# A change to a kernel

A Trainium2 kernel in Tile for eight cores. Each change is traced through the code before it is run; then its result is given, and at the end why.

## The inputs

From the reference program:

~~~python
D_MODEL = 1024
BATCH = 1
SEQ = 1024
DEPTH = 2
PLE_DIM = 256
N_HEADS_DIFF = 4
DIFF_HEAD_DIM = 128
DIFF_HALF = DIFF_HEAD_DIM // 2
N_HEADS_FOX = 4
FOX_HEAD_DIM = 128
DIFF_W = N_HEADS_DIFF * DIFF_HEAD_DIM
FOX_W = N_HEADS_FOX * FOX_HEAD_DIM
MIX_W_EVEN = DIFF_W + FOX_W
EVEN_IN = 3 * DIFF_W + 3 * FOX_W + N_HEADS_FOX
Q_BLOCK = 128
GLA_HEADS = 4
GLA_DK = (D_MODEL // 2) // GLA_HEADS
GLA_DV = D_MODEL // GLA_HEADS
GLA_LOWRANK = 16
GLA_GATE_NORM = 16.0
GLA_CHUNK = 64
MIX_W_ODD = GLA_HEADS * GLA_DV
ODD_IN = 2 * GLA_HEADS * GLA_DK + 2 * GLA_HEADS * GLA_DV + GLA_LOWRANK
D_FF = 4 * D_MODEL
EPS = 1e-6
N_EVEN = (DEPTH + 1) // 2
N_ODD = DEPTH // 2
kernel_name = "hybrid_diff_fox_gla_trunk"
_drawn_inputs = setup_float32
def setup_float32(seed: int = 0) -> dict:
    key = jax.random.key(0)
    ks = jax.random.split(key, 32)
    def nrm(k, shape, scale):
        return jax.random.normal(k, shape, jnp.float32) * scale
    def gain(k, shape):
        return 1.0 + 0.02 * jax.random.normal(k, shape, jnp.float32)
    return {
        "x": nrm(ks[0], (BATCH, SEQ, D_MODEL), 1.0),
        "p": nrm(ks[1], (DEPTH, BATCH, SEQ, PLE_DIM), 1.0),
        "norm_mix": gain(ks[2], (DEPTH, D_MODEL)),
        "norm_mlp": gain(ks[3], (DEPTH, D_MODEL)),
        "norm_ple": gain(ks[4], (DEPTH, D_MODEL)),
        "norm_final": gain(ks[5], (D_MODEL,)),
        "even_w_in": nrm(ks[6], (N_EVEN, D_MODEL, EVEN_IN), D_MODEL ** -0.5),
        "even_b_f": jax.random.uniform(ks[7], (N_EVEN, N_HEADS_FOX), jnp.float32, 1.0, 4.0),
        "lam_q1": nrm(ks[8], (N_EVEN, DIFF_HALF), 0.1),
        "lam_k1": nrm(ks[9], (N_EVEN, DIFF_HALF), 0.1),
        "lam_q2": nrm(ks[10], (N_EVEN, DIFF_HALF), 0.1),
        "lam_k2": nrm(ks[11], (N_EVEN, DIFF_HALF), 0.1),
        "diff_subln": gain(ks[12], (N_EVEN, DIFF_HEAD_DIM)),
        "even_w_o": nrm(ks[13], (N_EVEN, MIX_W_EVEN, D_MODEL), MIX_W_EVEN ** -0.5),
        "odd_w_in": nrm(ks[14], (N_ODD, D_MODEL, ODD_IN), D_MODEL ** -0.5),
        "odd_w_gk": nrm(ks[15], (N_ODD, GLA_LOWRANK, GLA_HEADS * GLA_DK), GLA_LOWRANK ** -0.5),
        "odd_b_gk": nrm(ks[16], (N_ODD, GLA_HEADS * GLA_DK), 0.1),
        "gla_onorm": gain(ks[17], (N_ODD, GLA_DV)),
        "odd_w_o": nrm(ks[18], (N_ODD, MIX_W_ODD, D_MODEL), MIX_W_ODD ** -0.5),
        "w_up": nrm(ks[19], (DEPTH, D_MODEL, D_FF), D_MODEL ** -0.5),
        "w_down": nrm(ks[20], (DEPTH, D_FF, D_MODEL), D_FF ** -0.5),
        "w_ple_gate": nrm(ks[21], (DEPTH, D_MODEL, D_MODEL), D_MODEL ** -0.5),
        "w_ple_proj": nrm(ks[22], (DEPTH, PLE_DIM, D_MODEL), PLE_DIM ** -0.5),
    }
def setup_float32(seed=0):
    import zlib
    import numpy as np
    out = dict(_drawn_inputs(seed))
    spreads = {}
    factors = {'norm_ple': 49.634,
     'norm_final': 7.282,
     'lam_k1': 8.0,
     'lam_q2': 8.0,
     'diff_subln': 5.114,
     'odd_b_gk': 3.101,
     'gla_onorm': 30.901,
     'norm_mlp': 2.786}
    for name, (base, spread) in spreads.items():
        noise = np.random.default_rng([zlib.crc32(name.encode()), seed]).standard_normal(out[name].shape)
        drawn = base * np.exp(spread * noise) if base else spread * noise
        out[name] = __import__('jax').numpy.asarray(drawn.astype(out[name].dtype))
    for name, factor in factors.items():
        out[name] = (out[name] * factor).astype(out[name].dtype)
    return out
def setup_inputs():
    return {k: jnp.asarray(v).astype(jnp.bfloat16) for k, v in setup_float32(0).items()}
~~~

## The kernel

This version passes the check below.

~~~python
import ml_dtypes
import numpy as np
import concourse.bass as bass
from concourse import mybir
from concourse.libnrt import PhysicalAddress, get_dma_mask_from_physical
from concourse.replica_groups import logical_to_physical_core_id
BF = mybir.dt.bfloat16
F32 = mybir.dt.float32
ACT = mybir.ActivationFunctionType
ALU = mybir.AluOpType
AX = mybir.AxisListType
GROUPS = [list(range(8))]
EPS = 1e-6
D = 1024
W_BUFS = 28
W_DEPTH = 3
NSUB = 4
SUB = 128 // NSUB
CLAMP = 16.0 * 80.0
ECAP = float(np.exp(80.0))
def input_shard_spec():
    return {}
def _tables():
    cols = np.zeros((8, 128, 16), np.float32)
    for r in range(8):
        if r < 4:
            cols[r, :, 0] = 64 ** -0.5
            cols[r, :64, 1] = 1.0
            cols[r, :, 3] = 1.0
        else:
            cols[r, :, 0] = 128 ** -0.5
            cols[r, :, 1] = 1.0
            cols[r, :, 2] = -1.0
        cols[r, :, 12] = 1.0 - cols[r, :, 3]
        cols[r, :, 13] = -0.5 * cols[r, :, 3]
        cols[r, :, 4:4 + r] = 1.0
    p = np.arange(128)
    f32c = np.zeros((128, 256), np.float32)
    f32c[:, :128] = (p[:, None] <= p[None, :])
    f32c[:, 128:] = np.eye(128)
    bfc = np.zeros((128, 384), np.float32)
    bfc[:, 0:128] = np.eye(128)
    bfc[:, 128:256] = np.where(p[None, :] <= p[:, None], 0.0, -1e30)
    bfc[:, 256:384] = (p[:, None] <= p[None, :])
    return cols.reshape(1024, 16), f32c, bfc.astype(ml_dtypes.bfloat16)
def bc(ap, axis, n):
    shape = list(ap.shape)
    shape[axis] = n
    return ap.broadcast_to(shape)
def kernel(tc, ins, outs):
    nc = tc.nc
    out = outs[0]
    tcols, tf32, tbf = _tables()
    d_cols = nc.inline_tensor(tcols, name="tcols")
    d_f32 = nc.inline_tensor(tf32, name="tf32")
    d_bf = nc.inline_tensor(tbf, name="tbf")
    pid = nc.sync.partition_id()
    sync = mybir.DependencyInfo(mybir.DependencyClass.Sync, mybir.DependencyReason.DATA)
    nosync = mybir.DependencyInfo(mybir.DependencyClass.NoSync, mybir.DependencyReason.DATA)
    with (
        tc.sbuf_pool(name="const", bufs=1) as cp,
        tc.sbuf_pool(name="act", bufs=1) as ap,
        tc.sbuf_pool(name="wts", bufs=W_BUFS) as wpool,
        tc.psum_pool(name="psB", bufs=4) as psB,
    ):
        pspX = tc.psum_pool(name="psX", bufs=2)
        psX = pspX.__enter__()
        pspS = tc.psum_pool(name="psS", bufs=2)
        psS = pspS.__enter__()
        def xps(name, shape=None, dt=F32):
            return psX.tile(shape or [128, 512], dt, name=name, tag="X")
        def sps(name):
            return psS.tile([128, 512], F32, name=name, tag="S")
        def ps(name, shape=None, dt=F32):
            return psB.tile(shape or [128, 512], dt, name=name, tag="B")
        cbf = cp.tile([128, 384], BF, name="cbf")
        cf = cp.tile([128, 256], F32, name="cf")
        cc_ = cp.tile([128, 16], F32, name="ccols")
        ident = cbf[:, 0:128]
        maskneg = cbf[:, 128:256]
        mask01 = cbf[:, 256:384]
        utri = cf[:, 0:128]
        identf = cf[:, 128:256]
        stA = tc.sbuf_pool(name="stageA", bufs=1)
        sa = stA.__enter__()
        qT1 = sa.tile([128, D], BF, name="qT1")
        qf = sa.tile([128, D], BF, name="qf")
        kT = sa.tile([128, D], BF, name="kT")
        vv = sa.tile([128, 8, 128], BF, name="vv")
        cB = sa.tile([128, 8, 128], F32, name="cB")
        stI = tc.sbuf_pool(name="stageI", bufs=1)
        si_ = stI.__enter__()
        xs = {}
        wq = si_.tile([128, 8, 128], BF, name="wq")
        wk = si_.tile([128, 8, 128], BF, name="wk")
        wv = si_.tile([128, 8, 129], BF, name="wv")
        win = ins["even_w_in"]
        qoff = pid * 128 + (pid // 4) * 1024
        def wcols(off, n):
            return win[0, :, bass.ds(off, n)].rearrange("(kt p) c -> p kt c", p=128)
        x = ins["x"]
        def ldx(i):
            xs[i] = si_.tile([128, D], BF, name="xs", tag="xs", bufs=4)
            nc.sync.dma_start(out=xs[i][:], in_=x[0, i * 128:(i + 1) * 128, :])
        nc.sync.dma_start(out=cbf[:], in_=d_bf[:, :])
        for i in range(4):
            ldx(i)
        nc.sync.dma_start(out=wv[:, :, 0:128], in_=wcols(qoff + 1024, 128))
        nc.sync.dma_start(out=wv[:, :, 128:129], in_=wcols(pid % 4 + 3072, 1), allow_slow_non_contiguous=True)
        nc.sync.dma_start(out=cc_[:], in_=d_cols[bass.ds(pid * 128, 128), :])
        nc.sync.dma_start(out=cf[:], in_=d_f32[:, :])
        nc.sync.dma_start(out=wq[:], in_=wcols(qoff, 128))
        nc.sync.dma_start(out=wk[:], in_=wcols(qoff + 512, 128))
        gl_rows = cp.tile([48, 128], BF, name="gl_rows")
        for i, n in enumerate(("norm_mix", "norm_mlp", "norm_ple")):
            nc.scalar.dma_start(out=gl_rows[i * 16:(i + 1) * 16, :], in_=ins[n][:, :].rearrange("l (k p) -> (l k) p", p=128))
        neghalf = cp.tile([128, 8], F32, name="neghalf")
        nc.gpsimd.memset(neghalf[:], -0.5)
        epst = cp.tile([128, 1], F32, name="epst")
        nc.gpsimd.memset(epst[:], EPS)
        onesf = cp.tile([128, 512], F32, name="onesf")
        nc.gpsimd.memset(onesf[:], 1.0)
        hist = []
        holds = {}
        def wload(src, shape):
            t = wpool.tile([128, 2048], BF, name="w", tag="w")
            n = 1
            for s in shape:
                n *= s
            v = t[:, :n]
            if len(shape) == 2:
                v = v.rearrange("p (a b) -> p a b", a=shape[0])
            d = nc.sync.dma_start(out=v, in_=src)
            if len(hist) >= W_DEPTH:
                tc.add_manual_dep(d.ins, hist[-W_DEPTH].ins.name, sync, reason="depth")
            if len(hist) in holds:
                tc.add_manual_dep(d.ins, holds[len(hist)], sync, reason="keep the queue clear for an exchange")
            hist.append(d)
            return v
        def load_rows(w, c0, cn, nch=4):
            return [wload(w[i * 256:(i + 1) * 256, c0:c0 + cn].rearrange("(kt p) f -> p kt f", p=128), [2, cn]) for i in range(nch)]
        gains = cp.tile([128, 48], F32, name="gains")
        def preload(name):
            tc.keep_in_program_order(nc.scalar.preload_act_table_set(name))
        preload("natural_log_exp_and_others")
        ssq = cp.tile([128, 8], F32, name="ssq")
        rst = cp.tile([128, 8], F32, name="rst")
        junk2 = si_.tile([128, D], BF, name="junk2")
        junk = si_.tile([128, D], BF, name="junk")
        xTh = {}
        man = tc.manual_schedule(engines={mybir.EngineType.PE, mybir.EngineType.DVE, mybir.EngineType.Activation})
        man.__enter__()
        wz = si_.tile([128, 512], BF, name="wz")
        nc.vector.memset(wz[:], 0.0)
        pwarm = xps("pwarm")
        def warm(n):
            for i in range(n):
                nc.tensor.matmul(pwarm[:], wz[:, 0:128], wz[:], start=True, stop=True)
        warm(7)
        rBk = si_.tile([128, 512], F32, name="rBk")
        dgx = si_.tile([128, 4, 128], F32, name="dgx")
        flc = cp.tile([128, 8], F32, name="flc")
        pvs = {}
        def sqx(i):
            nc.scalar.activation(junk[:], xs[i][:], ACT.Square, accum_out=ssq[:, i:i + 1])
        def load_T(i):
            if i % 4 == 0:
                xTh[i // 4] = si_.tile([128, 8, 512], BF, name="xT", tag="xT", bufs=1)
            for half in range(2):
                pt = ps("pxt", [128, 4, 128], BF)
                for j in range(4):
                    kt = half * 4 + j
                    nc.tensor.transpose(pt[:, j, :], xs[i][:, kt * 128:(kt + 1) * 128], ident)
                copy = nc.scalar.copy if i > 3 and half == 1 else nc.vector.tensor_copy
                copy(xTh[i // 4][:, half * 4:(half + 1) * 4, (i % 4) * 128:(i % 4 + 1) * 128], pt[:])
        def rstd_x(hh):
            rcols = slice(hh * 4, hh * 4 + 4)
            nc.scalar.activation(rst[:, rcols], ssq[:, rcols], ACT.Ln, scale=1.0 / D, bias=epst[:])
            nc.scalar.activation(rst[:, rcols], rst[:, rcols], ACT.Exp, scale=-0.5)
        def v_mm(hh):
            for b2 in range(2):
                pv = pvs[hh, b2] = (ps if hh == 0 else xps)("pv", [128, 2, 256])
                for j in range(2):
                    for kt in range(8):
                        nc.tensor.matmul(pv[:, j, 0:129], xTh[hh][:, kt, (b2 * 2 + j) * 128:(b2 * 2 + j + 1) * 128], wv[:, kt, :], start=(kt == 0), stop=(kt == 7))
        def v_evac(hh):
            for b2 in range(2):
                pv = pvs[hh, b2]
                rb = hh * 4 + b2 * 2
                nc.vector.tensor_tensor(out=flc[:, rb:rb + 2].unsqueeze(2), in0=pv[:, :, 128:129], in1=rst[:, rb:rb + 2].unsqueeze(2), op=ALU.mult)
                for j in range(2):
                    nc.scalar.activation(vv[:, rb + j, :], pv[:, j, 0:128], ACT.Copy, scale=rst[:, rb + j:rb + j + 1])
        def rdiag(hh):
            eng = nc.gpsimd if hh else nc.vector
            for j in range(4):
                eng.tensor_scalar(out=dgx[:, j, :], in0=identf, scalar1=rst[:, hh * 4 + j:hh * 4 + j + 1], scalar2=None, op0=ALU.mult)
        def rbcast(hh):
            prb = (ps if hh == 0 else xps)("prb")
            for j in range(4):
                nc.tensor.matmul(prb[:, j * 128:(j + 1) * 128], onesf[:, 0:128], dgx[:, j, :], start=True, stop=True)
            nc.scalar.copy(rBk[:], prb[:])
        def proj_qk(hh, w_):
            cs = slice(hh * 512, (hh + 1) * 512)
            p_ = (sps if hh == 0 else xps)("pqk")
            for kt in range(8):
                nc.tensor.matmul(p_[:], w_[:, kt, :], xTh[hh][:, kt, :], start=(kt == 0), stop=(kt == 7))
            return p_
        def evac_q(hh, p_):
            cs = slice(hh * 512, (hh + 1) * 512)
            nc.vector.scalar_tensor_tensor(out=qf[:, cs], in0=p_[:], scalar=cc_[:, 0:1], in1=rBk[:], op0=ALU.mult, op1=ALU.mult)
            nc.scalar.activation(qT1[:, cs], qf[:, cs], ACT.Copy, scale=cc_[:, 1:2])
        def evac_k(hh, p_):
            cs = slice(hh * 512, (hh + 1) * 512)
            nc.vector.tensor_tensor(out=kT[:, cs], in0=p_[:], in1=rBk[:], op=ALU.mult)
        def sq_dve(i):
            nc.vector.tensor_tensor_reduce(out=junk2[:], in0=xs[i][:], in1=xs[i][:], scale=1.0, scalar=0.0, op0=ALU.mult, op1=ALU.add, accum_out=ssq[:, i:i + 1])
        def fold(w_, n_, eng):
            eng.tensor_tensor(out=w_[:], in0=w_[:], in1=bc(gains[:, 0:8].unsqueeze(2), 2, n_), op=ALU.mult)
        utris = cp.tile([128, 128], F32, name="utris")
        nones = cp.tile([128, 128], F32, name="nones")
        nc.gpsimd.tensor_scalar(out=utris[:], in0=utri, scalar1=cc_[:, 2:3], scalar2=None, op0=ALU.mult)
        nc.gpsimd.tensor_scalar(out=nones[:], in0=onesf[:, 0:128], scalar1=cc_[:, 2:3], scalar2=None, op0=ALU.mult)
        for i in range(4):
            load_T(i)
            sqx(i)
            if i == 2:
                pg = ps("pg", [128, 48], BF)
                nc.tensor.transpose(pg[:], gl_rows[:], ident[0:48, 0:48])
                nc.vector.tensor_copy(gains[:], pg[:])
        warm(10)
        for i in range(4, 8):
            ldx(i)
        bfc = cp.tile([128, 1], BF, name="bfcol")
        nc.sync.dma_start(out=bfc[:], in_=bc(ins["even_b_f"][0:1, bass.ds(pid % 4, 1)], 0, 128))
        lamt = cp.tile([128, 4, 64], BF, name="lamt")
        for i, n in enumerate(("lam_q1", "lam_k1", "lam_q2", "lam_k2")):
            nc.sync.dma_start(out=lamt[:, i, :], in_=bc(ins[n][0:1, :], 0, 128))
        gsub = cp.tile([128, 128], BF, name="gsub")
        nc.sync.dma_start(out=gsub[:], in_=bc(ins["diff_subln"][0:1, :], 0, 128))
        gon = cp.tile([128, 256], BF, name="gon")
        nc.sync.dma_start(out=gon[:], in_=bc(ins["gla_onorm"][0:1, :], 0, 128))
        gfin = cp.tile([128, D], BF, name="gfin")
        wgk = cp.tile([17, 512], BF, name="wgk")
        nc.sync.dma_start(out=wgk[0:16, :], in_=ins["odd_w_gk"][0, :, :])
        nc.sync.dma_start(out=wgk[16:17, :], in_=ins["odd_b_gk"][0:1, :])
        xr = ap.tile([128, D], BF, name="xr")
        nc.sync.dma_start(out=xr[:], in_=x[0, bass.ds(pid * 128, 128), :])
        prow = [ap.tile([128, 256], BF, name=f"prow{i}") for i in range(2)]
        for i in range(2):
            nc.sync.dma_start(out=prow[i][:], in_=ins["p"][i, 0, bass.ds(pid * 128, 128), :])
        gs = cp.tile([128, 128], F32, name="gs")
        nc.gpsimd.tensor_scalar(out=gs[:], in0=gsub[:], scalar1=0.8, scalar2=cc_[:, 3:4], op0=ALU.mult, op1=ALU.mult)
        nc.gpsimd.tensor_scalar(out=gs[:], in0=gs[:], scalar1=cc_[:, 12:13], scalar2=None, op0=ALU.add)
        bff = cp.tile([128, 1], F32, name="bff")
        nc.gpsimd.tensor_copy(bff[:], bfc[:])
        rstd_x(0)
        fold(wv, 129, nc.vector)
        rdiag(0)
        fold(wq, 128, nc.vector)
        fold(wk, 128, nc.gpsimd)
        f1 = cp.tile([128, 8], F32, name="f1")
        f0 = cp.tile([128, 8], F32, name="f0")
        f2 = cp.tile([128, 9], F32, name="f2")
        fex = cp.tile([128, 8], F32, name="fex")
        coff = cp.tile([128, 8], F32, name="coff")
        nc.gpsimd.memset(f2[:], 0.0)
        cBf = cB[:].rearrange("p a b -> p (a b)")
        def f_pre(hh):
            c = slice(hh * 4, hh * 4 + 4)
            nc.vector.tensor_scalar(out=f0[:, c], in0=flc[:, c], scalar1=bff[:], scalar2=None, op0=ALU.add)
            nc.scalar.activation(f1[:, c], f0[:, c], ACT.Abs)
            nc.scalar.activation(f1[:, c], f1[:, c], ACT.Exp, scale=-1.0)
            nc.scalar.activation(f1[:, c], f1[:, c], ACT.Ln, bias=1.0)
        def f_scan(hh):
            c = slice(hh * 4, hh * 4 + 4)
            nc.vector.scalar_tensor_tensor(out=f2[:, hh * 4 + 1:hh * 4 + 5], in0=f0[:, c], scalar=0.0, in1=f1[:, c], op0=ALU.min, op1=ALU.subtract)
            nc.vector.tensor_tensor_scan(out=fex[:, c], data0=onesf[:, 0:4], data1=f2[:, c], initial=fex[:, 3:4] if hh else 0.0, op0=ALU.mult, op1=ALU.add)
        def f_mm(hh):
            pc = ps("pc", [128, 4])
            nc.tensor.matmul(pc[:], nones[:], fex[:, hh * 4:hh * 4 + 4], start=True, stop=True)
            pcb = ps("pcb", [128, 4, 128])
            for j in range(4):
                kb = hh * 4 + j
                nc.tensor.matmul(pcb[:, j, :], bc(f2[:, kb + 1:kb + 2], 1, 128), utris[:], start=True, stop=True)
            nc.scalar.copy(coff[:, hh * 4:hh * 4 + 4], pc[:])
            nc.vector.tensor_tensor(out=cB[:, hh * 4:hh * 4 + 4, :], in0=pcb[:], in1=bc(coff[:, hh * 4:hh * 4 + 4].unsqueeze(2), 2, 128), op=ALU.add)
        v_mm(0)
        v_evac(0)
        rbcast(0)
        sqx(4)
        f_pre(0)
        pq = proj_qk(0, wq)
        evac_q(0, pq)
        f_scan(0)
        sq_dve(5)
        pk = proj_qk(0, wk)
        evac_k(0, pk)
        sqx(6)
        f_mm(0)
        sqx(7)
        osend = ap.tile([128, 8, 128], BF, name="osend")
        orecv = ap.tile([128, 8, 128], BF, name="orecv")
        stB = tc.sbuf_pool(name="stageB", bufs=4)
        sb = stB.__enter__()
        order = (3, 2, 7, 6, 5, 4, 1, 0)
        T = [dict() for _ in order]
        def S(t, si):
            qb = order[t]
            cols = (qb + 1) * 128
            s = T[t]["s", si] = sps("s") if t < 2 else psA.tile([128, 1024], F32, name="s", tag="A")
            lo = 64 * si
            qt = qf if si else qT1
            for h0 in range(0, cols, 512):
                w = min(512, cols - h0)
                last = h0 + w == cols
                nc.tensor.matmul(s[:, h0:h0 + w], qt[lo:128, qb * 128:(qb + 1) * 128], kT[lo:128, h0:h0 + w], start=True, stop=not last, skip_group_check=True)
                if last:
                    nc.tensor.matmul(s[:, qb * 128:cols], ident, maskneg, start=False, stop=True, skip_group_check=True)
        def ttr(t, si):
            cols = (order[t] + 1) * 128
            s = T[t]["s", si]
            if si:
                T[t]["sm"] = sb.tile([128, 2], F32, name="sm")
            nm = sb.tile([128, 1], F32, name=f"nm{si}")
            e = T[t]["e", si] = sb.tile([128, D], BF, name=f"e{si}", bufs=3)
            u = sb.tile([128, D], F32, name="sneg", tag="sneg", bufs=3)
            nc.vector.tensor_tensor_reduce(out=u[:, 0:cols], in0=s[:, 0:cols], in1=cBf[:, 0:cols], scale=-1.0, scalar=3e38, op0=ALU.add, op1=ALU.min, accum_out=nm[:])
            nc.scalar.activation(e[:, 0:cols], u[:, 0:cols], ACT.Exp, bias=nm[:], scale=-1.0, accum_out=T[t]["sm"][:, si:si + 1])
        def recips(t):
            ri = T[t]["ri"] = sb.tile([128, 2], F32, name="ri")
            nc.vector.reciprocal(ri[:], T[t]["sm"][:])
        def ratio(t):
            rr = T[t]["rr"] = sb.tile([128, 1], F32, name="rr")
            eng = nc.gpsimd if 0 < t < 6 else nc.vector
            eng.tensor_scalar(out=rr[:], in0=T[t]["ri"][:, 1:2], scalar1=T[t]["sm"][:, 0:1], scalar2=nlam[:], op0=ALU.mult, op1=ALU.mult)
        def diag(t):
            dg = T[t]["dg"] = sb.tile([128, 128], BF, name="dg")
            eng = nc.gpsimd if 0 < t < 6 else nc.vector
            eng.tensor_scalar(out=dg[:], in0=ident, scalar1=T[t]["rr"][:], scalar2=None, op0=ALU.mult)
        def W(t):
            nk = order[t] + 1
            e0, e1, dg = T[t]["e", 0], T[t]["e", 1], T[t]["dg"]
            T[t]["wT"] = sb.tile([128, 8, 128], BF, name="wT", bufs=3)
            for k0 in range(0, nk, 4):
                pw = T[t]["pw", k0] = ps("pw", [128, 4, 128])
                for j in range(min(4, nk - k0)):
                    kb = k0 + j
                    nc.tensor.matmul(pw[:, j, :], e0[:, kb * 128:(kb + 1) * 128], ident, start=True, stop=False)
                    nc.tensor.matmul(pw[:, j, :], e1[:, kb * 128:(kb + 1) * 128], dg[:], start=False, stop=True)
        def wcopy(t, k0):
            nk = order[t] + 1
            if k0 < nk:
                kn = min(4, nk - k0)
                (nc.vector.tensor_copy if k0 == 0 else nc.scalar.copy)(T[t]["wT"][:, k0:k0 + kn, :], T[t]["pw", k0][:, 0:kn, :])
        def V(t):
            nk = order[t] + 1
            po = T[t]["po"] = ps("po", [128, 128])
            for kb in range(nk):
                nc.tensor.matmul(po[:], T[t]["wT"][:, kb, :], vv[:, kb, :], start=(kb == 0), stop=(kb == nk - 1))
            osq = T[t]["osq"] = sb.tile([128, 1], F32, name="osq")
        def onorm(t):
            po, osq = T[t]["po"], T[t]["osq"]
            oj = sb.tile([128, 128], F32, name="oj", bufs=1)
            nc.scalar.activation(oj[:], po[:], ACT.Square, scale=T[t]["ri"][:, 0:1], accum_out=osq[:])
            if t < 6:
                nc.gpsimd.tensor_scalar(out=osq[:], in0=osq[:], scalar1=1.0 / 128, scalar2=EPS, op0=ALU.mult, op1=ALU.add)
                nc.gpsimd.tensor_tensor(out=osq[:], in0=osq[:], in1=cc_[:, 13:14], op=ALU.pow)
                nc.gpsimd.tensor_tensor(out=osq[:], in0=osq[:], in1=T[t]["ri"][:, 0:1], op=ALU.mult)
            else:
                nc.scalar.activation(osq[:], osq[:], ACT.Ln, scale=1.0 / 128, bias=epst[:])
                nc.scalar.activation(osq[:], osq[:], ACT.Exp, scale=cc_[:, 13:14])
        def omul(t):
            if t >= 6:
                nc.vector.tensor_mul(T[t]["osq"][:], T[t]["osq"][:], T[t]["ri"][:, 0:1])
        def oscale(t):
            ob = T[t]["ob"] = sb.tile([128, 128], BF, name="ob")
            nc.vector.scalar_tensor_tensor(out=ob[:], in0=T[t]["po"][:], scalar=T[t]["osq"][:], in1=gs[:], op0=ALU.mult, op1=ALU.mult)
        def flip(t):
            pt = T[t]["pot"] = ps("pot", [128, 128], BF)
            nc.tensor.transpose(pt[:], T[t]["ob"][:], ident)
        def flipcopy(t):
            last = nc.vector.tensor_copy(osend[:, order[t], :], T[t]["pot"][:])
            if t == 7:
                holds[24] = last.ins.name
        S(0, 1)
        S(0, 0)
        rstd_x(1)
        rdiag(1)
        load_T(4)
        load_T(5)
        ttr(0, 1)
        load_T(6)
        load_T(7)
        ttr(0, 0)
        lt = cp.tile([128, 2, 64], F32, name="lt")
        ls = cp.tile([128, 2], F32, name="ls")
        lam4 = lamt[:].rearrange("p (a b) f -> p a b f", b=2)
        nc.vector.tensor_mul(lt[:], lam4[:, :, 0, :], lam4[:, :, 1, :])
        nc.vector.reduce_sum(ls[:], lt[:], axis=AX.X)
        le = cp.tile([128, 2], F32, name="le")
        nc.scalar.activation(le[:], ls[:], ACT.Exp)
        lam = cp.tile([128, 1], F32, name="lam")
        nc.gpsimd.tensor_sub(lam[:], le[:, 0:1], le[:, 1:2])
        nc.gpsimd.tensor_scalar(out=lam[:], in0=lam[:], scalar1=0.2, scalar2=cc_[:, 3:4], op0=ALU.add, op1=ALU.mult)
        nlam = cp.tile([128, 1], F32, name="nlam")
        nc.gpsimd.tensor_scalar(out=nlam[:], in0=lam[:], scalar1=-1.0, scalar2=None, op0=ALU.mult)
        v_mm(1)
        S(1, 1)
        S(1, 0)
        v_evac(1)
        f_pre(1)
        rbcast(1)
        recips(0)
        ratio(0)
        f_scan(1)
        diag(0)
        f_mm(1)
        pk = proj_qk(1, wk)
        ttr(1, 1)
        ttr(1, 0)
        evac_k(1, pk)
        pq = proj_qk(1, wq)
        evac_q(1, pq)
        W(0)
        pspS.__exit__(None, None, None)
        pspX.__exit__(None, None, None)
        pspA = tc.psum_pool(name="psA", bufs=2)
        psA = pspA.__enter__()
        S(2, 1)
        S(2, 0)
        for t in range(2, 12):
            def at(f, d, *args):
                if 0 <= t - d < 8:
                    f(t - d, *args)
            at(onorm, 3)
            at(ttr, 0, 1)
            at(wcopy, 2, 4)
            at(S, -1, 1)
            at(recips, 1)
            at(wcopy, 2, 0)
            at(V, 2)
            at(ttr, 0, 0)
            at(S, -1, 0)
            at(ratio, 1)
            at(omul, 3)
            at(flipcopy, 4)
            at(diag, 1)
            at(W, 1)
            at(oscale, 3)
            at(flip, 3)
        man.__exit__(None, None, None)
        with tc.collective(replica_groups=GROUPS, shared_outs=[orecv[:]], sems=1) as cc:
            (recv,) = cc.sems
            inc = cc.remote_dma_broadcast_einops(orecv[:], osend[:], remote_sem=recv, rearrange="R p S f -> S p R f")
            cc.wait_inc(recv, inc, acquire=[orecv[:]])
        stB.__exit__(None, None, None)
        stI.__exit__(None, None, None)
        stA.__exit__(None, None, None)
        ENG = {mybir.EngineType.PE, mybir.EngineType.DVE, mybir.EngineType.Activation}
        pspA.__exit__(None, None, None)
        pspC = tc.psum_pool(name="psC", bufs=4)
        psC = pspC.__enter__()
        def cps(name):
            return psC.tile([128, 512], F32, name=name, tag="C")
        man = tc.manual_schedule(engines=ENG)
        man.__enter__()
        stC = tc.sbuf_pool(name="stageC", bufs=1)
        sc = stC.__enter__()
        h = sc.tile([128, D], F32, name="h")
        hT = sc.tile([128, 8, 128], BF, name="hT")
        uT = sc.tile([128, 32, 128], BF, name="uT")
        pp = sc.tile([128, D], F32, name="pp")
        pT = sc.tile([128, 2, 128], BF, name="pT")
        jk = sc.tile([128, D], BF, name="jk")
        sq2 = sc.tile([128, 3], F32, name="sq2")
        sqa = sc.tile([128, 1], F32, name="sqa")
        rs = sc.tile([128, 1], F32, name="rs")
        rsh = sc.tile([128, 1], F32, name="rsh")
        rs2 = sc.tile([128, 1], F32, name="rs2")
        gate = sc.tile([128, D], F32, name="gate")
        ub = tc.sbuf_pool(name="ub", bufs=2)
        ubp = ub.__enter__()
        HF = [slice(0, 512), slice(512, 1024)]
        QS = [slice(0, 256), slice(256, 512)]
        wzero = sc.tile([128, 512], BF, name="wzero")
        nc.gpsimd.memset(wzero[:], 0.0)
        def sqp(i):
            c0, n = PIECES[i]
            nc.scalar.activation(jk[:, c0:c0 + n], h[:, c0:c0 + n], ACT.Square, scale=1.0 / 32, accum_out=sq2[:, i:i + 1])
        def rstd_a():
            nc.gpsimd.tensor_scalar(out=sqa[:], in0=sq2[:, 0:1], scalar1=sq2[:, 1:2], scalar2=EPS, op0=ALU.add, op1=ALU.add)
        def rstd_b():
            nc.gpsimd.tensor_tensor(out=rs[:], in0=sq2[:, 2:3], in1=sqa[:], op=ALU.add)
            nc.gpsimd.tensor_tensor(out=rs[:], in0=rs[:], in1=neghalf[:, 0:1], op=ALU.pow)
        def flip_h(q, gcol):
            pt = ps("ptr", [128, 2, 128], F32)
            for j in range(2):
                kt = q * 2 + j
                nc.tensor.transpose(pt[:, j, :], h[:, kt * 128:(kt + 1) * 128], identf)
            for j in range(2):
                kt = q * 2 + j
                g = gains[:, gcol + kt:gcol + kt + 1]
                if j == 0 and q < 3:
                    nc.scalar.activation(hT[:, kt, :], pt[:, j, :], ACT.Copy, scale=g)
                else:
                    nc.vector.tensor_scalar(out=hT[:, kt, :], in0=pt[:, j, :], scalar1=g, scalar2=None, op0=ALU.mult)
        def enter_block(gcol, early=None, fill=(0, 0, 0)):
            sqp(0)
            flip_h(0, gcol)
            flip_h(1, gcol)
            warm(fill[0])
            sqp(1)
            rstd_a()
            flip_h(2, gcol)
            warm(fill[1])
            if early is not None:
                early()
            sqp(2)
            rstd_b()
            flip_h(3, gcol)
            warm(fill[2])
        def warm(n):
            if n:
                pwm = ps("pwm")
                for i in range(n):
                    nc.tensor.matmul(pwm[:], ident, wzero[:], start=True, stop=True)
        def proj_seq(lhs, wch, ys, hf):
            for kt in range(8):
                nc.tensor.matmul(ys[hf], lhs[:, kt, :], wch[kt // 2][:, kt % 2, HF[hf]], start=(kt == 0), stop=(kt == 7))
        PIECES = [(0, 512), (512, 256), (768, 256)]
        def three(name):
            return [cps(name + str(i))[:, 0:n] for i, (c0, n) in enumerate(PIECES)]
        def mlp(l):
            wup, wdn = ins["w_up"], ins["w_down"]
            enter_block(16 + 8 * l)
            nc.gpsimd.tensor_tensor(out=rs2[:], in0=rs[:], in1=rs[:], op=ALU.mult)
            y = three("y")
            dws = {}
            def up(g):
                ws = [wload(wup[l, :, (g * 2 + i) * 256:(g * 2 + i + 1) * 256].rearrange("(kt p) f -> p kt f", p=128), [8, 256]) for i in range(2)]
                pu = ps("pu", [128, 4, 128])
                for kq in range(4 if g == 0 else 1):
                    for j in range(4):
                        for kt in (range(kq * 2, kq * 2 + 2) if g == 0 else range(8)):
                            nc.tensor.matmul(pu[:, j, :], ws[j // 2][:, kt, (j % 2) * 128:(j % 2) * 128 + 128], hT[:, kt, :], start=(kt == 0 and j == 0), stop=(kt == 7), skip_group_check=True)
                r = ubp.tile([128, 4, 128], F32, name="r")
                nc.scalar.activation(r[:], pu[:], ACT.Relu)
                nc.vector.tensor_mul(uT[:, g * 4:g * 4 + 4, :], r[:], r[:])
            def down(g, hfs):
                if g not in dws:
                    dws[g] = [wload(wdn[l, (g * 2 + i) * 256:(g * 2 + i + 1) * 256, :].rearrange("(kt p) f -> p kt f", p=128), [2, 1024]) for i in range(2)]
                for i in hfs:
                    c0, n = PIECES[i]
                    for j in range(4):
                        ft = g * 4 + j
                        nc.tensor.matmul(y[i], uT[:, ft, :], dws[g][j // 2][:, j % 2, c0:c0 + n], start=(ft == 0), stop=(ft == 31))
            def fin(i):
                c0, n = PIECES[i]
                cs = slice(c0, c0 + n)
                nc.vector.scalar_tensor_tensor(out=h[:, cs], in0=y[i], scalar=rs2[:], in1=h[:, cs], op0=ALU.mult, op1=ALU.add)
            up(0)
            for g in range(1, 8):
                up(g)
                down(g - 1, (0, 1, 2) if g < 7 else (0,))
            down(7, (0,))
            fin(0)
            for i in (1, 2):
                down(6, (i,))
                down(7, (i,))
                fin(i)
        pw = {}
        def ple_a(l):
            pw[l] = wload(ins["w_ple_proj"][l].rearrange("(kt p) f -> p kt f", p=128), [2, 1024])
            pt = ps("ppt", [128, 2, 128], BF)
            for j in range(2):
                nc.tensor.transpose(pt[:, j, :], prow[l][:, j * 128:(j + 1) * 128], ident)
            nc.scalar.copy(pT[:], pt[:])
        def ple_b(l, hf):
            pj = pw[l, hf] = ps("ppj")
            for j in range(2):
                nc.tensor.matmul(pj[:], pT[:, j, :], pw[l][:, j, HF[hf]], start=(j == 0), stop=(j == 1))
        def ple_c(l, hfs=(0, 1)):
            for hf in hfs:
                nc.scalar.activation(pp[:, HF[hf]], pw[l, hf][:], ACT.Copy, scale=0.5)
        def ple(l):
            wch = load_rows(ins["w_ple_gate"][l], 0, 1024)
            z = three("z")
            def zmm(i, kts):
                c0, n = PIECES[i]
                for kt in kts:
                    nc.tensor.matmul(z[i], hT[:, kt, :], wch[kt // 2][:, kt % 2, c0:c0 + n], start=(kt == 0), stop=(kt == 7))
            enter_block(32 + 8 * l, lambda: zmm(0, range(2)))
            nc.gpsimd.tensor_scalar(out=rsh[:], in0=rs[:], scalar1=0.5, scalar2=None, op0=ALU.mult)
            zmm(0, range(2, 6))
            zmm(1, range(4))
            zmm(0, range(6, 8))
            zmm(1, range(4, 8))
            zmm(2, range(8))
            for q4 in range(4):
                cs = slice(q4 * 256, (q4 + 1) * 256)
                zq = z[0][:, q4 * 256:q4 * 256 + 256] if q4 < 2 else z[q4 - 1]
                nc.scalar.activation(gate[:, cs], zq, ACT.Tanh, scale=rsh[:])
                nc.vector.scalar_tensor_tensor(out=gate[:, cs], in0=gate[:, cs], scalar=1.0, in1=pp[:, cs], op0=ALU.add, op1=ALU.mult)
                (nc.gpsimd if q4 < 2 else nc.vector).tensor_tensor(out=h[:, cs], in0=h[:, cs], in1=gate[:, cs], op=ALU.add)
        nc.sync.dma_start(out=gfin[:], in_=bc(ins["norm_final"][:].unsqueeze(0), 0, 128))
        preload("exp_and_others")
        ple_a(0)
        warm(2)
        for hf in range(2):
            ple_b(0, hf)
        ple_c(0)
        warm(2)
        wo = load_rows(ins["even_w_o"][0], 0, 1024)
        y = three("yo")
        for i, (c0, n) in enumerate(PIECES):
            cs = slice(c0, c0 + n)
            for kt in range(8):
                nc.tensor.matmul(y[i], orecv[:, kt, :], wo[kt // 2][:, kt % 2, cs], start=(kt == 0), stop=(kt == 7))
            nc.vector.tensor_add(h[:, cs], y[i], xr[:, cs])
        mlp(0)
        ple(0)
        wi = ins["odd_w_in"][0]
        stG = tc.sbuf_pool(name="stageG", bufs=1)
        sg = stG.__enter__()
        wgl = sg.tile([128, 8, 16], BF, name="wgl")
        nc.sync.dma_start(out=wgl[:], in_=wi[:, 3072:3088].rearrange("(kt p) c -> p kt c", p=128))
        glr = sg.tile([128, 16], BF, name="glr")
        glT = sg.tile([17, 128], BF, name="glT")
        nc.gpsimd.memset(glT[:], 1.0)
        kk = [sg.tile([128, 4, 128], BF, name=f"kd{s}") for s in range(NSUB)]
        for s in range(NSUB - 1):
            nc.gpsimd.memset(kk[s][:, :, (s + 1) * SUB:128], 0.0)
        g1 = sg.tile([128, 4, 128], F32, name="g1")
        Bc = sg.tile([128, 4, 128], F32, name="Bc")
        eBL = sg.tile([128, 4], F32, name="eBL")
        BL16 = sg.tile([128, 4], F32, name="BL16")
        mid16 = sg.tile([128, 4, NSUB], F32, name="mid16")
        tmp = sg.tile([128, 4, 128], F32, name="tmpE")
        kvs = sg.tile([128, 8, 65], F32, name="kvs")
        kvr = sg.tile([128, 8, 65], F32, name="kvr")
        kvsb = kvs[:].bitcast(BF)
        kvrb = kvr[:].bitcast(BF)
        pfs = sg.tile([128, 8, 128], BF, name="pfs")
        pfr = sg.tile([128, 8, 128], BF, name="pfr")
        stt = sg.tile([128, 5, 128], F32, name="stt")
        nc.gpsimd.memset(pfs[:, 0, :], 0.0)
        Eq = g1
        qd = sg.tile([128, 4, 128], BF, name="qd")
        aT = sg.tile([128, 4, 128], BF, name="aT")
        eb = tmp
        qe = sg.tile([128, 4, 128], BF, name="qe")
        gsb = sg.tile([128, D], F32, name="gsb")
        rs2h = sg.tile([128, 1], F32, name="rs2h")
        v1 = uT[:, 0:8, :].rearrange("p a b -> p (a b)")
        og = uT[:, 16:24, :].rearrange("p a b -> p (a b)")
        kt_b = uT[:, 24:28, :]
        kn_ = uT[:, 28:32, :]
        wvc = load_rows(wi, 1024, 1024)
        def wqk_load(c0):
            return [wload(wi[:, c0 + b2 * 256:c0 + (b2 + 1) * 256].rearrange("(kt p) f -> p kt f", p=128), [8, 256]) for b2 in range(2)]
        wk_ = wqk_load(512)
        wq_ = wqk_load(0)
        wgc = load_rows(wi, 2048, 1024)
        vps = [cps(f"pvv{i}")[:] for i in range(2)]
        def v0(kts):
            for kt in kts:
                nc.tensor.matmul(vps[0], hT[:, kt, :], wvc[kt // 2][:, kt % 2, HF[0]], start=(kt == 0), stop=(kt == 7))
        def qk_mm(w, pqk, b2, js=(0, 1), kts=range(8)):
            for j in js:
                for kt in kts:
                    nc.tensor.matmul(pqk[:, b2 * 2 + j, :], w[b2][:, kt, j * 128:(j + 1) * 128], hT[:, kt, :], start=(kt == 0), stop=(kt == 7))
        enter_block(8, lambda: v0(range(2)), fill=(2, 1, 0))
        preload("natural_log_exp_and_others")
        nc.gpsimd.tensor_tensor(out=rs2[:], in0=rs[:], in1=rs[:], op=ALU.mult)
        nc.gpsimd.tensor_scalar(out=rsh[:], in0=rs[:], scalar1=0.5, scalar2=None, op0=ALU.mult)
        nc.gpsimd.tensor_scalar(out=rs2h[:], in0=rs2[:], scalar1=0.5, scalar2=None, op0=ALU.mult)
        v0(range(2, 6))
        pgl = ps("pgl", [128, 16])
        for kt in range(8):
            nc.tensor.matmul(pgl[:], hT[:, kt, :], wgl[:, kt, :], start=(kt == 0), stop=(kt == 7))
        v0(range(6, 8))
        nc.vector.tensor_scalar(out=glr[:], in0=pgl[:], scalar1=rs[:], scalar2=None, op0=ALU.mult)
        nc.scalar.activation(v1[:, HF[0]], vps[0], ACT.Copy, scale=rs2[:])
        pgt = ps("pgt", [16, 128], BF)
        nc.tensor.transpose(pgt[:], glr[:], ident)
        nc.vector.tensor_copy(glT[0:16, :], pgt[:])
        pk1 = cps("pk1")[:].rearrange("p (a b) -> p a b", a=4)
        qk_mm(wk_, pk1, 0, (0,), range(4))
        pxs = [ps(f"px{b2}", [128, 2, 128]) for b2 in range(2)]
        for hd in range(4):
            nc.tensor.matmul(pxs[hd // 2][:, hd % 2, :], wgk[:, hd * 128:(hd + 1) * 128], glT[:], start=True, stop=True)
        qk_mm(wk_, pk1, 0, (0,), range(4, 8))
        qk_mm(wk_, pk1, 0, (1,))
        qk_mm(wk_, pk1, 1)
        proj_seq(hT, wvc, vps, 1)
        H2 = [slice(0, 2), slice(2, 4)]
        def g_act(b2):
            hs = H2[b2]
            nc.scalar.activation(g1[:, hs], pxs[b2][:], ACT.Abs)
            nc.scalar.activation(g1[:, hs], g1[:, hs], ACT.Exp, scale=-1.0)
            nc.scalar.activation(g1[:, hs], g1[:, hs], ACT.Ln, bias=1.0)
        def g_scan(b2):
            hs = H2[b2]
            nc.vector.scalar_tensor_tensor(out=g1[:, hs], in0=pxs[b2][:], scalar=0.0, in1=g1[:, hs], op0=ALU.min, op1=ALU.subtract)
            for hd in (2 * b2, 2 * b2 + 1):
                nc.vector.tensor_tensor_scan(out=Bc[:, hd, :], data0=onesf[:, 0:128], data1=g1[:, hd, :], initial=0.0, op0=ALU.mult, op1=ALU.add)
            nc.vector.tensor_scalar(out=BL16[:, hs].unsqueeze(2), in0=Bc[:, hs, 127:128], scalar1=1.0 / 16, scalar2=None, op0=ALU.mult)
        def k_dec(b2):
            for hd in (2 * b2, 2 * b2 + 1):
                nc.scalar.activation(tmp[:, hd, :], Bc[:, hd, :], ACT.Exp, scale=-1.0 / 16, bias=BL16[:, hd:hd + 1])
        def k_scaled(b2):
            nc.vector.tensor_tensor(out=kt_b[:, H2[b2]], in0=pk1[:, H2[b2]], in1=tmp[:, H2[b2]], op=ALU.mult)
        def k_flip(b2):
            pkn = ps("pkn", [128, 2, 128], BF)
            for j in range(2):
                nc.tensor.transpose(pkn[:, j, :], kt_b[:, b2 * 2 + j, :], ident)
            nc.vector.tensor_copy(kn_[:, H2[b2]], pkn[:])
        def kv_mm(b2):
            pkv = ps("pkv", [128, 2, 256])
            for j in range(2):
                hd = b2 * 2 + j
                nc.tensor.matmul(pkv[:, j, :], kn_[:, hd, :], v1[:, hd * 256:(hd + 1) * 256], start=True, stop=True)
            return pkv
        def kv_evac(b2, pkv, copy):
            return copy(kvsb[:, b2 * 4:b2 * 4 + 4, 0:128], pkv[:].rearrange("p h (s v) -> p (h s) v", s=2))
        g_act(0)
        g_act(1)
        g_scan(0)
        k_dec(0)
        g_scan(1)
        nc.scalar.activation(v1[:, HF[1]], vps[1], ACT.Copy, scale=rs2[:])
        k_dec(1)
        nc.scalar.activation(eBL[:], BL16[:], ACT.Exp)
        preload("exp_and_others")
        k_scaled(0)
        k_flip(0)
        pkv0 = kv_mm(0)
        k_scaled(1)
        kv_evac(0, pkv0, nc.scalar.copy)
        k_flip(1)
        nc.vector.tensor_copy(kvs[:, :, 64:65].rearrange("p (h s) o -> p h (s o)", s=2), bc(eBL[:].unsqueeze(2), 2, 2))
        pkv1 = kv_mm(1)
        holds[62] = kv_evac(1, pkv1, nc.vector.tensor_copy).ins.name
        with tc.collective(replica_groups=GROUPS, shared_outs=[kvr[:], pfr[:]], sems=2) as cc:
            s1, s2 = cc.sems
            i1 = cc.remote_dma_broadcast_einops(kvr[:], kvs[:], remote_sem=s1, rearrange="R p S f -> S p R f")
            cc.wait_inc(s1, i1, acquire=[kvr[:]])
            pq1 = cps("pq1")[:].rearrange("p (a b) -> p a b", a=4)
            ple_a(1)
            for b2 in range(2):
                qk_mm(wq_, pq1, b2)
            pgs = []
            for hf in range(2):
                pgg = ps("pgg")
                for kt in range(8):
                    nc.tensor.matmul(pgg[:], hT[:, kt, :], wgc[kt // 2][:, kt % 2, HF[hf]], start=(kt == 0), stop=(kt == 7))
                pgs.append(pgg)
            nc.vector.tensor_scalar(out=mid16[:], in0=Bc[:].rearrange("p h (s i) -> p h s i", s=NSUB)[:, :, :, SUB // 2 - 1], scalar1=1.0 / 16, scalar2=None, op0=ALU.mult)
            B16 = Bc[:].rearrange("p h (s i) -> p (h s) i", s=NSUB)
            nc.vector.tensor_tensor(out=Eq[:].rearrange("p h (s i) -> p (h s) i", s=NSUB), in0=B16, in1=bc(B16[:, :, SUB // 2 - 1:SUB // 2], 2, SUB), op=ALU.subtract)
            nc.vector.tensor_scalar(out=Eq[:], in0=Eq[:], scalar1=CLAMP, scalar2=-CLAMP, op0=ALU.min, op1=ALU.max)
            eds = {}
            def ed_exp(s):
                n = (s + 1) * SUB
                ed = eds[s] = sg.tile([128, 4, 128], F32, name="ed", bufs=4)
                for hd in range(4):
                    nc.scalar.activation(ed[:, hd, 0:n], Bc[:, hd, 0:n], ACT.Exp, scale=-1.0 / 16, bias=mid16[:, hd, s:s + 1])
            def k_mul(s):
                n = (s + 1) * SUB
                nc.vector.scalar_tensor_tensor(out=kk[s][:, :, 0:n], in0=eds[s][:, :, 0:n], scalar=ECAP, in1=pk1[:, :, 0:n], op0=ALU.min, op1=ALU.mult)
            nc.scalar.activation(eb[:], Bc[:], ACT.Exp, scale=1.0 / 16)
            ed_exp(3)
            nc.scalar.activation(Eq[:], Eq[:], ACT.Exp, scale=1.0 / 16)
            ed_exp(2)
            k_mul(3)
            ed_exp(1)
            nc.vector.scalar_tensor_tensor(out=qe[:], in0=pq1, scalar=128 ** -0.5, in1=eb[:], op0=ALU.mult, op1=ALU.mult)
            nc.scalar.copy(pfs[:, 1, :], kvrb[:, 0, 0:128])
            for r in range(1, 7):
                for c in (slice(0, 64), slice(64, 128)):
                    prev = kvrb[:, 0, 0:128] if r == 1 else stt[:, r - 2, :]
                    dst = pfs[:, 7, :] if r == 6 else stt[:, r - 1, :]
                    nc.vector.scalar_tensor_tensor(out=dst[:, c], in0=prev[:, c], scalar=kvr[:, r, 64:65], in1=kvrb[:, r, c], op0=ALU.mult, op1=ALU.add)
            nc.scalar.copy(pfs[:, 2:5, :], stt[:, 0:3, :])
            holds[64] = nc.scalar.copy(pfs[:, 5:7, :], stt[:, 3:5, :]).ins.name
            ed_exp(0)
            nc.vector.scalar_tensor_tensor(out=qd[:], in0=pq1, scalar=128 ** -0.5, in1=Eq[:], op0=ALU.mult, op1=ALU.mult)
            k_mul(2)
            k_mul(1)
            k_mul(0)
            i2 = cc.remote_dma_broadcast_einops(pfr[:], pfs[:], remote_sem=s2, rearrange="R p S f -> S p R f")
            cc.wait_inc(s2, i2, acquire=[pfr[:]])
        ple_b(1, 0)
        pa = ps("pa", [128, 4, 128])
        for hd in range(4):
            for s in range(NSUB):
                nc.tensor.matmul(pa[:, hd, s * SUB:(s + 1) * SUB], kk[s][:, hd, :], qd[:, hd, s * SUB:(s + 1) * SUB], start=True, stop=True, skip_group_check=True)
        nc.vector.tensor_tensor(out=aT[:], in0=pa[:], in1=bc(mask01.unsqueeze(1), 1, 4), op=ALU.mult)
        po2 = [cps(f"pgo{i}") for i in range(2)]
        def pov(hd):
            return po2[hd // 2][:, (hd % 2) * 256:(hd % 2) * 256 + 256]
        for hd in range(4):
            nc.tensor.matmul(pov(hd), aT[:, hd, :], v1[:, hd * 256:(hd + 1) * 256], start=(hd % 2 == 0), stop=False, skip_group_check=True)
        for hf in range(2):
            nc.scalar.activation(gate[:, HF[hf]], pgs[hf][:], ACT.Tanh, scale=rsh[:])
            nc.scalar.activation(gsb[:, HF[hf]], pgs[hf][:], ACT.Copy, scale=rs2h[:])
            nc.vector.scalar_tensor_tensor(out=gsb[:, HF[hf]], in0=gate[:, HF[hf]], scalar=1.0, in1=gsb[:, HF[hf]], op0=ALU.add, op1=ALU.mult)
            eng = nc.gpsimd if hf == 0 else nc.vector
            eng.tensor_tensor(out=gsb[:, HF[hf]].rearrange("p (a b) -> p a b", a=2), in0=gsb[:, HF[hf]].rearrange("p (a b) -> p a b", a=2), in1=bc(gon[:].unsqueeze(1), 1, 2), op=ALU.mult)
        ple_c(1, (0,))
        wo1 = load_rows(ins["odd_w_o"][0], 0, 1024)
        osq = sg.tile([128, 4], F32, name="osq4")
        for hd in range(4):
            nc.tensor.matmul(pov(hd), qe[:, hd, :], pfr[:, 2 * hd:2 * hd + 2, :], start=False, stop=True, skip_group_check=True)
        ple_b(1, 1)
        warm(6)
        for b2 in range(2):
            c2 = slice(2 * b2, 2 * b2 + 2)
            for hd in (2 * b2, 2 * b2 + 1):
                nc.scalar.activation(jk[:, 0:256], pov(hd), ACT.Square, scale=1.0 / 16, accum_out=osq[:, hd:hd + 1])
            nc.vector.tensor_scalar(out=osq[:, c2], in0=osq[:, c2], scalar1=rs2[:], scalar2=EPS, op0=ALU.mult, op1=ALU.add)
            nc.gpsimd.tensor_tensor(out=osq[:, c2], in0=osq[:, c2], in1=neghalf[:, 0:2], op=ALU.pow)
        for hd in range(4):
            ohs = slice(hd * 256, (hd + 1) * 256)
            nc.vector.scalar_tensor_tensor(out=og[:, ohs], in0=pov(hd), scalar=osq[:, hd:hd + 1], in1=gsb[:, ohs], op0=ALU.mult, op1=ALU.mult)
        def flip_o(half):
            pt = ps("pto", [128, 4, 128], BF)
            for j in range(4):
                kt = half * 4 + j
                nc.tensor.transpose(pt[:, j, :], og[:, kt * 128:(kt + 1) * 128], ident)
            nc.scalar.copy(hT[:, half * 4:half * 4 + 2, :], pt[:, 0:2, :])
            (nc.scalar.copy if half == 0 else nc.vector.tensor_copy)(hT[:, half * 4 + 2:half * 4 + 4, :], pt[:, 2:4, :])
        yo = three("yo1")
        def yomm(i, kts):
            c0, n = PIECES[i]
            for kt in kts:
                nc.tensor.matmul(yo[i], hT[:, kt, :], wo1[kt // 2][:, kt % 2, c0:c0 + n], start=(kt == 0), stop=(kt == 7))
        flip_o(0)
        yomm(0, range(4))
        flip_o(1)
        ple_c(1, (1,))
        for i in (1, 2):
            yomm(i, range(4))
        for i, (c0, n) in enumerate(PIECES):
            cs = slice(c0, c0 + n)
            yomm(i, range(4, 8))
            nc.vector.tensor_add(h[:, cs], yo[i], h[:, cs])
        stG.__exit__(None, None, None)
        stF = tc.sbuf_pool(name="stageF", bufs=1)
        sf = stF.__enter__()
        fo = sf.tile([128, D], BF, name="fo")
        fa = sf.tile([128, 8, D], BF, name="fa")
        mlp(1)
        ple(1)
        for i in (1, 0, 2):
            sqp(i)
        rstd_a()
        rstd_b()
        man.__exit__(None, None, None)
        HS = [slice(i * 256, i * 256 + 256) for i in range(4)]
        with tc.collective(replica_groups=GROUPS, shared_outs=[fa[:]], sems=4) as cc:
            for i in range(4):
                nc.vector.scalar_tensor_tensor(out=fo[:, HS[i]], in0=h[:, HS[i]], scalar=rs[:], in1=gfin[:, HS[i]], op0=ALU.mult, op1=ALU.mult)
            for arm in tc.SwitchCoreId([mybir.EngineType.Pool]):
                me = arm.logical % 8
                phys = logical_to_physical_core_id(arm.logical - me, arm.node_id_4)
                if me == 0:
                    total = 0
                    for r in range(1, 8):
                        src = logical_to_physical_core_id(arm.logical + r, arm.node_id_4)
                        total += bin(get_dma_mask_from_physical(src, phys)).count("1")
                    cc.wait_entry_barrier(synchronizes=[fa[:, 0, 0:2]])
                    for i in range(4):
                        cc.wait_inc(cc.sems[i], total, acquire=[fa[:, 1:8, HS[i]]])
                else:
                    peer = PhysicalAddress.from_phys(phys, node_id=arm.node_id_4)
                    mask = get_dma_mask_from_physical(arm.pa.phys, phys)
                    for i in range(4):
                        cc.remote_dma(fa[:, me, HS[i]], fo[:, HS[i]], remote_sem=cc.sems[i], pid=peer.pnc, routing_id=peer.rid, dma_engine_mask=mask)
        with tc.If(pid == 0):
            nc.sync.dma_start(out=out[0, 0:128, :], in_=fo[:])
            for i in range(4):
                nc.sync.dma_start(out=out[0, 128:1024, HS[i]].rearrange("(r p) f -> p r f", p=128), in_=fa[:, 1:8, HS[i]])
        stF.__exit__(None, None, None)
        ub.__exit__(None, None, None)
        stC.__exit__(None, None, None)
        pspC.__exit__(None, None, None)
~~~

## The check

Each version is built for the chip and then run in the instruction-level simulator with its race detector on. The run must end, and the outputs must be finite and agree with the reference within bounds. A version can fail by a data race, a semaphore race, a deadlock, NaN or inf, wrong values, a read of memory that it has not written, or a refusal by the build. The simulator fills memory that was never written with NaN and refuses most reads of bytes that still belong to an earlier tile. Tile gives a tile its slot at its first write; tiles of one tag take their slots in the order in which the code first writes them, while other ready work may be reordered; a deadlock over slots is found when the kernel is built.

## Change 1, to the kernel above

~~~diff
--- before.py
+++ after.py
@@ -777,10 +777,10 @@
             nc.vector.scalar_tensor_tensor(out=qe[:], in0=pq1, scalar=128 ** -0.5, in1=eb[:], op0=ALU.mult, op1=ALU.mult)
             nc.scalar.copy(pfs[:, 1, :], kvrb[:, 0, 0:128])
             for r in range(1, 7):
-                for c in (slice(0, 64), slice(64, 128)):
+                for eng, c in ((nc.gpsimd, slice(64, 128)), (nc.vector, slice(0, 64))):
                     prev = kvrb[:, 0, 0:128] if r == 1 else stt[:, r - 2, :]
                     dst = pfs[:, 7, :] if r == 6 else stt[:, r - 1, :]
-                    nc.vector.scalar_tensor_tensor(out=dst[:, c], in0=prev[:, c], scalar=kvr[:, r, 64:65], in1=kvrb[:, r, c], op0=ALU.mult, op1=ALU.add)
+                    eng.scalar_tensor_tensor(out=dst[:, c], in0=prev[:, c], scalar=kvr[:, r, 64:65], in1=kvrb[:, r, c], op0=ALU.mult, op1=ALU.add)
             nc.scalar.copy(pfs[:, 2:5, :], stt[:, 0:3, :])
             holds[64] = nc.scalar.copy(pfs[:, 5:7, :], stt[:, 3:5, :]).ins.name
             ed_exp(0)
~~~

### Trace

1. There is one hunk, inside the second collective block. The inner loop changes from two DVE passes, columns 0:64 then 64:128, to `(nc.gpsimd, slice(64, 128))` first and `(nc.vector, slice(0, 64))` second. The instruction is `eng.scalar_tensor_tensor`. Buffers are `kvr`/`kvrb`, `stt` and `pfs`, all SBUF. Shapes, tags, PSUM, weight-load counts and semaphores `s1`, `s2` stay as written.

2. Are the indices the same set? Before: r=1..6 over both halves, 12 instructions. After: the same 12, six per engine.
 - r=1: `prev = kvrb[:, 0, 0:128]`, dst `stt[:, 0, :]`.
 - r=3: prev `stt[:, 1, :]`, dst `stt[:, 2, :]`.
 - r=6: prev `stt[:, 4, :]`, dst `pfs[:, 7, :]`.
 Each instruction reads `prev[:, c]` and writes `dst[:, c]` with the same `c`, so Pool's chain never needs columns 0:64 and DVE's never needs 64:128. The arithmetic `prev * decay + kv` is unchanged.

3. Where does the scalar lie against the data? `kvr` is F32 [128, 8, 65], so `kvrb` is [128, 8, 130] in bf16. Columns 0:128 are data and 128:130 are F32 column 64. Pool reads `kvrb[:, r, 64:128]`, which is F32 columns 32:64, plus `kvr[:, r, 64:65]`. Both engines read the scalar and neither writes it, so there is no hazard. The sender fills column 64 by `nc.vector.tensor_copy(kvs[:, :, 64:65]...`, and `kv_evac` fills 0:128. All bytes read have been received.

4. Is Pool ordered after the arrival of `kvr`? `cc.wait_inc(s1, i1, acquire=[kvr[:]])` declares the acquisition of the whole tile, and the new reads follow it in the code. They are accesses to the same tracked tile, so Tile gives Pool's reads the same dependency that DVE's had.

5. Within Pool, r=2 reads what r=1 wrote. The Trainium skill, on the GPSIMD engine, warns that consecutive Pool instructions are no barrier between cores when partitions of another core are read. Here every operand spans partitions 0..127 in the same position, so core k reads only partitions 16k..16k+15, which it wrote itself. Tile also tracks the write-to-read pair. The DVE chain is now back to back without the second half in between: a same-engine read after write that needs a wait, which Tile generates from the overlap of `stt[:, r - 1, 0:64]`. `manual_schedule` names an order for PE, DVE and Activation; the code contains no hand semaphore there to go missing.

6. Do later readers see Pool's half? `nc.scalar.copy(pfs[:, 2:5, :], stt[:, 0:3, :])` and `nc.scalar.copy(pfs[:, 5:7, :], stt[:, 3:5, :])` read all 128 columns, so they depend on both engines' writes. The broadcast `i2` reads `pfs[:]`, whose row 7 is now half Pool and half DVE. Rows 0 and 1 come from the memset and the ACT copy. All eight rows are written before the broadcast by tracked accesses.

7. Could Pool block itself? Pool is not in the manual set, so Tile may place ready work. The new instructions need only `kvr` and `stt`. `holds[64]` makes weight load 64 wait for the ACT copy, which now also waits for Pool. For a cycle, Pool would have to queue in front something that itself waits for the new chain, through load 64, `pfr` or work placed after this copy. Later Pool work such as the `gsb` multiply and the `osq` power has producers on ACT or DVE placed after this copy in the manual order, so it is not ready earlier. Broadcast `i2` itself needs the chain's result. No cycle appears.

8. Is the other order a hazard: Pool's r instruction precedes DVE's r in the code? If overlap is judged coarsely by row, a false cross-engine edge runs forward in code order only. That costs time and cannot close a loop.

9. Are the operands legal for Pool? All are SBUF: F32 or bf16 tensors, an F32 [P, 1] scalar, and bf16 output at `pfs[:, 7, 64:128]`. No PSUM is touched, unlike the neighbouring `qe`, `qd` and `k_mul` instructions, which stay on DVE. The printed kernel runs `tensor_scalar` with pointer scalars and `tensor_tensor` on Pool, but never `scalar_tensor_tensor`; the Trainium skill does not say whether Pool takes that opcode. This remains open. Sharing the SBUF port with DVE delays one engine, and changes no value.

10. No fault is established. The riskiest new access is Pool's read of `kvr`, closed by `cc.wait_inc(s1, i1, acquire=[kvr[:]])`; the ACT copies of `stt` join both halves before the broadcast. The main remaining risk is a refusal of the opcode on Pool, which no printed line shows. The forecast is a pass.

Verdict before the run: it passes the check (chance of passing: 77 in 100).

### Result

The version was refused by the build.

~~~text
ValueError: I-1904: Engine Pool is invalid for TensorScalarPtr instruction. Must be DVE. A scalar_tensor_tensor runs only on the Vector engine (DVE), and the compiler refuses the program. Use nc.vector.scalar_tensor_tensor
~~~

## Trying a fix

I-1904 refuses `scalar_tensor_tensor` on Pool and allows it only on DVE; step 9 left exactly this open. The changed line `eng.scalar_tensor_tensor(...)` issues it with `eng` set to `nc.gpsimd` for columns 64:128, once for each r from 1 to 6. Every other printed `scalar_tensor_tensor` is on `nc.vector`. The repair must keep that half on Pool in forms the kernel already runs there: `tensor_scalar` with a pointer scalar for the product, then `tensor_tensor` for the sum. The product gets its own F32 tile `stp`: at r=6 `dst` is bf16, so a product held there would be rounded before the add, and `stt[:, 4, :]` is still needed by the ACT copy.

~~~diff
--- before.py
+++ after.py
@@ -644,4 +644,5 @@
         pfr = sg.tile([128, 8, 128], BF, name="pfr")
         stt = sg.tile([128, 5, 128], F32, name="stt")
+        stp = sg.tile([128, 64], F32, name="stp")
         nc.gpsimd.memset(pfs[:, 0, :], 0.0)
         Eq = g1
@@ -781,5 +782,9 @@
                     prev = kvrb[:, 0, 0:128] if r == 1 else stt[:, r - 2, :]
                     dst = pfs[:, 7, :] if r == 6 else stt[:, r - 1, :]
-                    eng.scalar_tensor_tensor(out=dst[:, c], in0=prev[:, c], scalar=kvr[:, r, 64:65], in1=kvrb[:, r, c], op0=ALU.mult, op1=ALU.add)
+                    if c.start == 64:
+                        eng.tensor_scalar(out=stp[:], in0=prev[:, c], scalar1=kvr[:, r, 64:65], scalar2=None, op0=ALU.mult)
+                        eng.tensor_tensor(out=dst[:, c], in0=stp[:], in1=kvrb[:, r, c], op=ALU.add)
+                    else:
+                        eng.scalar_tensor_tensor(out=dst[:, c], in0=prev[:, c], scalar=kvr[:, r, 64:65], in1=kvrb[:, r, c], op0=ALU.mult, op1=ALU.add)
             nc.scalar.copy(pfs[:, 2:5, :], stt[:, 0:3, :])
             holds[64] = nc.scalar.copy(pfs[:, 5:7, :], stt[:, 3:5, :]).ins.name
~~~

Pool now gets only instruction forms, and F32/bf16 mixes, that other printed lines already give it. The F32 product keeps the sum's precision. `stp` adds 256 bytes per partition to a stage that counts to roughly 200,000 of about 212,000 usable. Its six reuses are Pool-only, at matching partitions, and tracked. The remaining risk is a fault hidden behind the refusal, such as the ordering of Pool's `kvr` reads or of the broadcast after both halves; the tracked accesses make it small. Chance of passing: 88 in 100.

The patched version passed the check.

The run confirms that the refusal is gone and that the split chain passes in the simulator; the patched version was not run on a chip. It cures the fault and keeps columns 64:128 on Pool, giving up the fused instruction there for two per r. Two details of the forecast are off. "Its six reuses" are six uses of `stp`, so five reuses. At r=6 Pool's sum takes F32 `in0`, bf16 `in1` and bf16 output, while `fold` has the two inputs the other way round.

## Why change 1 failed

The deciding rule comes from the build's message: `scalar_tensor_tensor`, here a multiply by a scalar and then an add of a second tensor, runs only on DVE, and the pairing of Pool with it is refused whatever the two operations, the buffers, the column ranges or the waits. Before the change both column halves were issued through `nc.vector`, which kept these lines legal. Which of the six Pool instructions the build met is not said; likely the first, at r=1.

The trace in hindsight. Step 9 met the place and wrote "This remains open." Step 10 named the refusal as the main remaining risk, yet the verdict was a pass at 77, in effect treating the opcode as legal on Pool.

The printed kernel gave a strong hint. Each of its `scalar_tensor_tensor` calls is written `nc.vector.`, while its Pool compute calls are `tensor_scalar`, `tensor_tensor`, `tensor_sub`, `tensor_copy` and `memset`. Where it picks between the two engines, as in `eng = nc.gpsimd if hh else nc.vector`, the instruction is `tensor_scalar`, and elsewhere `tensor_tensor`. That pattern is evidence, not the rule itself.

The dependency and column tracing in steps 2 to 8 was not tested by the first run, since the build refused the program. The patched version keeps the same split of columns and passed, which agrees with that tracing.

To carry over. When a change moves an instruction from `nc.vector` to `nc.gpsimd`, check first that Pool takes that very opcode: `tensor_scalar` and `tensor_tensor` are built on Pool in this kernel, while `scalar_tensor_tensor` is refused there.
